# A change to a kernel

A Trainium2 kernel in raw Bass. Each change is traced through the code before it is run; then its result is given, and at the end why.

## The inputs

From the reference program:

~~~python
D_MODEL = 2048
BATCH = 1
SEQ = 256
DEPTH = 1
N_MIXERS = 4
GROUP_WIDTH = D_MODEL // N_MIXERS
N_HEADS_GLA = 4
N_HEADS_GDN = 4
N_POOL_GROUPS = 4
N_HEADS_FOX = 4
HEAD_DIM = GROUP_WIDTH // 4
GLA_KEY_DIM = HEAD_DIM // 2
GLA_GATE_RANK = 16
GLA_GATE_TAU = 16.0
GDN_CONV = 4
POOL_WINDOWS = (2, 4, 8, 16)
POOL_GROUP_DIM = GROUP_WIDTH // N_POOL_GROUPS
CHUNK = 64
FOX_BLOCK = 128
D_FF = 256 * int(math.ceil(8 * D_MODEL / 3 / 256))
FFN_CONV = 3
EPS = 1e-6
IN_SPLITS = (
    N_HEADS_GLA * GLA_KEY_DIM,
    N_HEADS_GLA * GLA_KEY_DIM,
    GROUP_WIDTH,
    GROUP_WIDTH,
    GLA_GATE_RANK,
    3 * GROUP_WIDTH,
    GROUP_WIDTH,
    N_HEADS_GDN,
    N_HEADS_GDN,
    GROUP_WIDTH,
    GROUP_WIDTH,
    GROUP_WIDTH,
    GROUP_WIDTH,
    N_HEADS_FOX,
)
IN_WIDTH = sum(IN_SPLITS)
SPLIT_IDX = tuple(sum(IN_SPLITS[:i + 1]) for i in range(len(IN_SPLITS) - 1))
HEAD_DIM_2 = 64
NSA_HEADS = 16
NSA_KV_HEADS = 2
NSA_HPG = NSA_HEADS // NSA_KV_HEADS
NEG = -1e30
def setup_inputs(seed=0):
    out = dict(first_inputs(seed))
    for name, value in second_inputs(seed + 1).items():
        if name != "x":
            out[name + "_2"] = value
    return out
def setup_inputs(seed=0):
    import zlib
    import numpy as np
    out = dict(_drawn_inputs(seed))
    spreads = {}
    factors = {'gla_w_lr': 3.4,
     'gla_b_lr': 8.0,
     'gla_norm': 4.491,
     'gdn_a_log': 6.163,
     'gdn_norm': 5.134,
     'pool_scale': 3.726,
     'fox_f_bias': 116.848,
     'ffn_conv_b': 8.0,
     'attn_norm_2': 7.218,
     'cmp_pos_k_2': 8.0,
     'sinks_2': 38.136,
     'ffn_norm_2': 41.7,
     'final_norm_2': 22.082,
     'cmp_pos_v_2': 8.0}
    for name, (base, spread) in spreads.items():
        noise = np.random.default_rng([zlib.crc32(name.encode()), seed]).standard_normal(out[name].shape)
        drawn = base * np.exp(spread * noise) if base else spread * noise
        out[name] = jnp.asarray(drawn.astype(out[name].dtype))
    for name, factor in factors.items():
        out[name] = (out[name] * factor).astype(out[name].dtype)
    return out
~~~

## The kernel

This version passes the check below. Parts that the changes do not touch are left out, as marked.

~~~python
from contextlib import ExitStack
import concourse.bass as bass
import numpy as np
from concourse import mybir
ALU = mybir.AluOpType
ACT = mybir.ActivationFunctionType
F32 = mybir.dt.float32
I32 = mybir.dt.int32
U32 = mybir.dt.uint32
X_AXIS = mybir.AxisListType.X
P = 128
T = 256
NT = T // P
D = 2048
KT = D // P
NB = 512
SLOTS = 4
KS = KT // SLOTS
HD = 128
DK = 64
CH = 64
# ... lines 22 to 26 left out
POOL_U, FOX_Q, FOX_K, FOX_V, FOX_F, W1 = 3608, 4120, 4632, 5144, 5656, 5660
QA, KC, VC, KSL, VSL, KW, VW, GATE, QB, KB, VB, W2 = 0, 1024, 1152, 1280, 1408, 1536, 1664, 1792, 1840, 2864, 2992, 3120
NCMP = 15
# ... lines 30 to 36 stand in the diff
VEC = {
    "norm_mix": (0, 0, 16), "norm_ffn": (0, 16, 16), "attn_norm": (0, 32, 16), "ffn_norm2": (0, 48, 16),
# ... lines 39 to 45 left out
def tables():
# ... lines 47 to 49 left out
    cols = {}
# ... lines 51 to 85 left out
    at, off = {}, 0
    for name, c in cols.items():
        at[name] = (off, c.shape[1])
        off += c.shape[1]
    return at, np.concatenate([np.asarray(c, np.float32) for c in cols.values()], axis=1)
TAB_AT, TAB = tables()
STEPS = {
# ... lines 93 to 96 left out
    "gdn_act": (("gdn_beta", 1), ("gdn_alog", 1), ("conv0", 1), ("conv_silu", 1), ("qk_sq", 1), ("qk_root", 1), ("gdn_ecum", 1),
# ... lines 98 to 104 stand in the diff
        self.eng, self.at, self.own, self.n, self.turn = eng, at, own, {}, None
    def __call__(self, ins, name=None, wait=True):
# ... lines 107 to 109 left out
        if wait:
            turn = self.turn * self.per[name] if self.turn is not None and self.per[name] != 1 else self.turn
            self.eng.wait_ge(*self.at(name, self.n[name] if self.turn is None else turn + self.n[name]))
    def begin(self, i, **per):
        self.per, self.turn, self.before = per, i, dict(self.n)
    def end(self, turns):
        for name, n in self.n.items():
            passed = n - self.before.get(name, 0)
            assert passed == self.per.get(name, 0), (name, passed)
            self.n[name] = n + (turns - 1) * passed
        self.turn = None
def build(nc, a, out, scratch, dbg):
    ctx = ExitStack()
    sb = lambda n, s, d=F32: ctx.enter_context(nc.sbuf_tensor(n, s, d))
    sems = {}
    def sem(name):
        name = STEP_OF[name][0] if name in STEP_OF else name
        if name not in sems:
            sems[name] = ctx.enter_context(nc.semaphore(name))
        return sems[name]
    def at(name, n):
        return sem(name), n + STEP_OF[name][1] if name in STEP_OF else n
    tab = sb("tab", [P, TAB.shape[1]])
    tb = lambda name, w=None: tab[:, TAB_AT[name][0]:TAB_AT[name][0] + (w or TAB_AT[name][1])]
    ident = tb("ident")
    ones = tb("ones")
    vrows = sb("vrows", [P, 4, P])
    vcols = sb("vcols", [P, 4, P])
    vc = lambda name, k=0, n=1: vcols[:, VEC[name][0], VEC[name][1] + k:VEC[name][1] + k + n]
    small = sb("small", [P, 4 + 4 + 4 + 16])
    x = sb("x", [P, NT, D])
    ring = sb("ring", [P, SLOTS, KS, NB])
    hT = sb("hT", [P, KT, T])
    yT = sb("yT", [P, KT, T])
    xs = yT[:].rearrange("p k t -> p (k t)").rearrange("p (t d) -> p t d", t=NT)
# ... lines 145 to 152 stand in the diff
    ps = ctx.enter_context(nc.psum_tensor("ps", [P, 8, NB], F32))
    flat_proj = proj[:].rearrange("p t n -> p (t n)")
    def carve(base, sizes):
        views, off = {}, 0
        for name, shape in sizes.items():
            n = int(np.prod(shape))
            v = base[:, off:off + n]
            if len(shape) == 2:
                v = v.rearrange("p (a b) -> p a b", b=shape[1])
            elif len(shape) == 3:
                v = v.rearrange("p (a b c) -> p a b c", b=shape[1], c=shape[2])
            views[name] = v
            off += n
        assert off <= base.shape[1], (off, base.shape)
        return views
# ... lines 168 to 170 left out
    pool = carve(hT[:].rearrange("p k t -> p (k t)"), {"u": (4, T + 16), "w": (4, T + 16), "w2": (4, T + 16), "pw": (4, P), "w_lr": (1, T)})
# ... lines 172 to 178 stand in the diff
        "v": (4, 512), "att": (2, T), "qe": (2, T), "ke": (2, T), "ke_tok": (8, P), "state": (2, P)})
# ... lines 180 to 193 left out
    ffn = carve(arena[:], {"y": (1, NB), "y2": (2, NB), "gate": (4, T), "act": (2, 4, T)})
# ... lines 195 to 203 left out
    hst = carve(vrows[:].rearrange("p a b -> p (a b)"), {
        "w2": (2, P), "gate": (6, 16), "max": (NU, 2), "sum": (NU, 2), "sink": (NU, 2), "esink": (NU, 2), "hb": (1, 2)})
# ... lines 206 to 212 stand in the diff
    PICKS = HEADS * TOP
# ... lines 214 to 222 left out
    ROWS = len(row_slots)
# ... lines 224 to 230 left out
    def _(sp):
        def load(name, dst, src):
            sp.dma_start(dst, src).then_inc(sem(name), 16)
# ... lines 234 to 246 stand in the diff
                   "pool_scale": "pool_scale", "conv01": "ffn_conv_w", "pos_k": "cmp_pos_k_2", "pos_v": "cmp_pos_v_2",
                   "conv2": "ffn_conv_w", "conv_b": "ffn_conv_b", "b_mod1": "b_mod", "b_mod2": "b_mod"}[name]
            skip = {"conv2": 88, "b_mod2": 48}.get(name, 0)
# ... lines 250 to 273 stand in the diff
                load("gla_v_in", gla["v"][CH * half:CH * (half + 1), c, :],
                     proj[CH * (c % 2):CH * (c % 2 + 1), c // 2, GLA_V:GLA_V + 512])
        stream(w1v["w_out"], BLK["out1"], 4, 0)
        sp.wait_ge(*at("x_done", 1))
# ... lines 278 to 297 left out
        sp.wait_ge(*at("bias_saved", 16))
# ... lines 299 to 301 left out
        for t in range(NT):
            sp.wait_ge(*at("out_row", t + 1))
            sp.dma_start(out[0, P * t:P * (t + 1), :], x[:, t]).then_inc(sem("out_saved"), 16)
# ... lines 305 to 312 stand in the diff
        N = T + 16
# ... lines 314 to 317 left out
        pool_eng.wait_ge(g0, n0)
# ... lines 319 to 328 left out
        for n in range(16):
# ... lines 330 to 336 left out
            plink(pool_eng.tensor_tensor(d, d, qv, ALU.mult), "pair_q", wait=False)
        for phase, table in enumerate((a["peer_u_2"], a["peer_v_2"])):
            for t in range(NT):
                pool_eng.wait_ge(*at("experts", t + 1))
                base = PICKS * (NT * phase + t)
                with pool_eng.Fori(0, PICKS // (2 * ROWS)) as i:
                    for half in range(2):
# ... lines 344 to 353 stand in the diff
    def _(act):
        link = Chain(act, at, "act_chain")
        act.wait_ge(*at("c_in", 16))
        act.activation(c_col[:], c_col[:], ACT.Silu).then_inc(sem("cond"), 1)
        act.wait_ge(*at("vec_T", 1))
        turned = ps[:, 7, :].rearrange("p (a b) -> p a b", b=P)
        act.copy(vcols[:, 0:3, 0:120], turned[:, 0:3, 0:120]).then_inc(sem("vcols"), 1)
        act.copy(vcols[:, 3, 0:32], turned[:, 3, 0:32]).then_inc(sem("vcols"), 1)
        def norm(n, scaled=True):
# ... lines 363 to 370 left out
            act.activation(xs[:, 1], x[:, 1], ACT.Copy, scale=stat[:, 7:8]).then_inc(sem("xs_act"), 1)
        def norm_cols(n, scale, shift):
            for g in range(0, 8, 2):
                act.wait_ge(*at("hT_turned", n * 8 + g + 1))
                for k in range(2):
                    f = 2 * g + k
# ... lines 377 to 394 stand in the diff
        act_turn = lambda ins: ins.then_inc(sem("turn_act"), 1)
        def log1p_exp(n, e, out):
# ... lines 397 to 402 stand in the diff
        act.wait_ge(*at("fox_max", 1))
# ... lines 404 to 426 left out
        for b in range(2):
            act.wait_ge(*at("ke_turned", b + 1))
            act.copy(gla["ke_tok"][0:CH, 4 * b:4 * b + 4, :], ps[0:CH, 5 + b, :].rearrange("p (n d) -> p n d", d=P)).then_inc(sem("ke_tok"), 1)
        for n in range(16):
# ... lines 431 to 436 stand in the diff
                act.activation(sq[:, NB * j:NB * (j + 1)], ps[:, 6 + j, :], ACT.Square).then_inc(sem("o_sq"), 1)
# ... lines 438 to 480 left out
        for lv in range(1, len(LEVELS)):
            act.wait_ge(*at("inv_x", lv))
            act.copy(flat("X")[:, 0:NB], ps[:, 4, :])
            act.copy(flat("X")[:, NB:2 * NB], ps[:, 5, :]).then_inc(sem("inv_x_out"), 1)
        act.wait_ge(*at("gdn_w", 1))
        act.copy(flat("wT")[:, 0:NB], ps[:, 6, :])
        act.copy(flat("wT")[:, NB:2 * NB], ps[:, 7, :]).then_inc(sem("gdn_w_out"), 1)
        head_norm(1, gdn["sq"].rearrange("p a b -> p (a b)")[:, 0:1024])
        def residual_evac(blk, ev):
            for i in range(4):
# ... lines 491 to 497 stand in the diff
        norm(1)
        norm_cols(1, mod_col[:, 48:64], mod_col[:, 32:48])
        act.wait_ge(*at("ffn_credit", 1))
        with act.Fori(0, 11) as i:
            act.wait_ge(*at("unit_used", i * 8 + SLOTS * (BLK["up"] + 1)))
            act.wait_ge(*at("up_free", i + 1))
            for f in range(4):
                act.activation(ffn["gate"][:, f, :], ps[:, f, 0:T], ACT.Identity, scale=vcols[:, 2, bass.ds(i * 4 + f, 1)],
                               bias=vcols[:, 2, bass.ds(i * 4 + (44 + f), 1)]).then_inc(sem("conv_tap2"), 1)
            act.wait_ge(*at("gate_free", i + 2))
            act.activation(ffn["gate"], ffn["gate"], ACT.Silu).then_inc(sem("gate_silu"), 1)
# ... lines 509 to 511 left out
        with act.Fori(2, DOWN - 1, 2) as i:
            for par in range(2):
                act.wait_ge(*at("unit_used", i * SLOTS + SLOTS * (BLK["down"] - 1 + par)))
                act.copy(ffn["act"][:, par], act_store[:, bass.ds(i * 4 + 4 * par, 4), :]).then_inc(sem("staged"), 1)
        act.wait_ge(*at("unit_used", SLOTS * (BLK["down"] + DOWN - 2)))
        act.copy(ffn["act"][:, 0], act_store[:, 4 * (DOWN - 1):4 * DOWN, :]).then_inc(sem("staged"), 1)
        act.wait_ge(*at("x_done", 2))
        norm(2, scaled=False)
        act.wait_ge(*at("x_done", 3))
# ... lines 521 to 528 stand in the diff
        for m in range(2):
            act.wait_ge(*at("cmp_hid", m + 1))
            act.wait_ge(*at("cmp_hb", m + 1))
            act.activation(hyb["hid"][:, m, :], ps[:, 2 + m, 0:30], ACT.Gelu_apprx_tanh, bias=hst["hb"][:, 0, m:m + 1]).then_inc(sem("cmp_gelu"), 1)
# ... lines 533 to 582 left out
# ... lines 583 to 610 stand in the diff
            for g in range(8):
                if g >= 4:
                    pe.wait_ge(sem("hT_vec" if g % 2 else "hT_act"), n * 4 + (g - 4) // 2 + 1)
                for k in range(2):
                    for t in range(NT):
                        f = 2 * g + k
                        ins = pe.transpose(ps[:, g % 4, (NT * k + t) * P:(NT * k + t + 1) * P], xs[:, t, P * f:P * (f + 1)], ident)
# ... lines 618 to 641 stand in the diff
                pe.wait_ge(*turn_taken(g - 4))
            for k in range(tiles):
                for t in range(NT):
# ... lines 645 to 654 stand in the diff
        pe.matmul(ps[:, 4, 4:8], ones, lf[:, 0:4], start=False, stop=True, skip_group_check=True).then_inc(sem("fox_cum"), 1)
        pe.wait_ge(*at("fox_cum_out", 1))
        for h in range(4):
            for t in range(NT):
                ins = pe.transpose(ps[:, 5 + h // 2, (NT * (h % 2) + t) * P:(NT * (h % 2) + t + 1) * P],
                                   fox["cum"][:, 0, 4 * t + h:4 * t + h + 1].to_broadcast([P, P]), ident)
# ... lines 661 to 666 stand in the diff
                pe.wait_ge(*at("fox_logit", h - 1))
            pe.matmul(ps[:, bank, 0:P], fox["q"][:, h, 0:P], fox["k"][:, h, 0:P], start=True, stop=True)
            pe.matmul(ps[:, bank, P:3 * P], fox["q"][:, h, P:T], fox["k"][:, h, :], start=True, stop=True).then_inc(sem("fox_score"), 1)
        def fox_values(h):
            bank = (4, 7)[h % 2]
# ... lines 672 to 680 left out
        for h in range(4):
# ... lines 682 to 686 left out
            if h >= 1:
# ... lines 688 to 694 stand in the diff
            ins = pe.matmul(ps[:, 5 + g // 2, T * (g % 2):T * (g % 2 + 1)], pool["pw"][:, g, :], src[:, g, 16:T + 16], start=True, stop=True)
        ins.then_inc(sem("pool_y"), 1)
# ... lines 697 to 703 stand in the diff
# ... lines 704 to 713 left out
        for n in range(16):
# ... lines 715 to 717 left out
            dst = ps[:, 4 + g, 0:T].rearrange("p (c t) -> p c t", c=4)[:, :, t0:CH]
            pe.wait_ge(*at("pair_q", n + 1))
            for s in range(8):
                key = 8 * sblk + s
# ... lines 722 to 727 stand in the diff
        for c in range(4):
            for h in range(4):
                g, r = h // 2, slice(CH * (h % 2), CH * (h % 2) + CH)
                dst = ps[:, 6 + h % 2, T * g + CH * c:T * g + CH * (c + 1)]
# ... lines 732 to 849 left out
                    pe.wait_ge(sem(f"slot{s}"), i * 32 + 16 * (BLK["up"] + m + 1))
# ... lines 851 to 854 left out
                    ins.then_inc(sem("unit_used"), 1)
        pe.wait_ge(*at("gate_free", 12))
        pe.wait_ge(*at("up_free", 12))
        def down_group(i, j, par, start, stop):
            pe.wait_ge(*at("staged", i + (j + 1)))
            for s in range(SLOTS):
                pe.wait_ge(sem(f"slot{s}"), i * 16 + 16 * (BLK["down"] + j + 1))
# ... lines 862 to 865 left out
                ins.then_inc(sem("unit_used"), 1)
# ... lines 867 to 872 left out
# ... lines 873 to 880 stand in the diff
# ... lines 881 to 899 left out
        def score(i, g, u):
# ... lines 901 to 904 left out
            off = P * (1 - t)
# ... lines 906 to 971 left out
                pe.wait_ge(sem(f"slot{s}"), i * 16 + 16 * (BLK["wq"] + 1))
# ... lines 973 to 976 left out
                ins.then_inc(sem("unit_used"), 1)
# ... lines 978 to 985 left out
# ... lines 986 to 993 stand in the diff
            vec.wait_ge(*at("root", n + 1))
            vec.reciprocal(stat[:, 6:8], stat[:, 4:6]).then_inc(sem("rstd"), 1)
            vec.wait_ge(*at("rstd", n + 1))
            if scaled:
                vec.tensor_scalar(xs[:, 0], x[:, 0], stat[:, 6:7], None, ALU.mult).then_inc(sem("xs_vec"), 1)
        def norm_cols(n, scale, shift):
            for g in range(1, 8, 2):
                vec.wait_ge(*at("hT_turned", n * 8 + g + 1))
                for k in range(2):
                    f = 2 * g + k
                    bank = ps[:, g % 4, T * k:T * (k + 1)]
                    if shift is not None:
                        ins = vec.tensor_scalar(hT[:, f, :], bank, scale[:, f:f + 1], shift[:, f:f + 1], ALU.mult, ALU.add)
                    else:
# ... lines 1008 to 1055 stand in the diff
        vec_turn = lambda ins, wait=False: link(ins, "turn_vec", wait)
        z2 = fox["z"][:, 0, :].rearrange("p (t h) -> p t h", t=NT)
        link(vec.tensor_tensor(z2, proj[:, :, FOX_F:FOX_F + 4], small[:, 0:4].unsqueeze(1).to_broadcast([P, NT, 4]), ALU.add))
        link(vec.scalar_tensor_tensor(out=fox["e"], in0=fox["z"], scalar=-1.0, in1=fox["z"], op0=ALU.mult, op1=ALU.max), "abs_z")
        for j in range(2):
            vec_turn(vec.tensor_copy(fox["k"][:, 2 * j:2 * j + 2, :], taken(FOX_T + 2 + j).rearrange("p (h t) -> p h t", h=2)))
# ... lines 1062 to 1067 stand in the diff
        link(vec.tensor_copy(fox["cum"][:, 0, :], ps[:, 4, 0:8]), "fox_cum_out")
# ... lines 1069 to 1076 left out
        for h in range(4):
            bank = (4, 7)[h % 2]
# ... lines 1079 to 1105 left out
        link(vec.scalar_tensor_tensor(out=gla["e"], in0=gla["z"], scalar=-1.0, in1=gla["z"], op0=ALU.mult, op1=ALU.max), "abs_z")
        vec.wait_ge(*at("ln_z", 2))
        link(vec.scalar_tensor_tensor(out=gla["z"], in0=gla["z"], scalar=0.0, in1=gla["e"], op0=ALU.min, op1=ALU.subtract))
# ... lines 1109 to 1172 left out
        link(vec.scalar_tensor_tensor(out=gdn["e"], in0=gdn["z"], scalar=-1.0, in1=gdn["z"], op0=ALU.mult, op1=ALU.max), "abs_z")
# ... lines 1174 to 1182 left out
        link(vec.scalar_tensor_tensor(out=gdn["z"], in0=gdn["z"], scalar=0.0, in1=gdn["g"], op0=ALU.max, op1=ALU.add))
        vec.wait_ge(*at("gdn_alog", 1))
        link(vec.scalar_tensor_tensor(out=by_tile(gsm("g")), in0=by_tile(gsm("z")), scalar=-1.0,
                                      in1=gdn["decay"].to_broadcast([P, NT, 4]), op0=ALU.mult, op1=ALU.mult), "gdn_g")
# ... lines 1187 to 1201 left out
        link(vec.scalar_tensor_tensor(out=q4, in0=q4, scalar=HD ** -0.5, in1=gdn["sq"][:, 0:4, :], op0=ALU.mult, op1=ALU.mult), "qk_norm")
# ... lines 1203 to 1229 left out
        link(vec.tensor_tensor(gdn["off"], gdn["LT"], wide("level1"), ALU.mult))
# ... lines 1231 to 1240 left out
            link(vec.tensor_tensor(gdn["off"], gdn["LT"], wide(f"level{LEVELS[lv]}"), ALU.mult), "inv_off")
# ... lines 1242 to 1257 left out
        for c in range(4):
# ... lines 1259 to 1262 left out
            if c < 3:
                vec.wait_ge(*at("gdn_dstate", c + 1))
                vec.wait_ge(*at("gdn_o", c + 1))
                for h in range(4):
                    st, ds = gdn["state"][:, h, :], ps[:, 5, P * h:P * (h + 1)]
# ... lines 1268 to 1274 left out
        vec.memset(stat[:, 13:14], 0.0).then_inc(sem("gate_free"), 1)
        vec.memset(stat[:, 12:13], 0.0).then_inc(sem("up_free"), 1)
        vec.memset(stat[:, 11:12], 0.0).then_inc(sem("ffn_credit"), 1)
        def residual_add(blk, ev, gate):
            for i in range(4):
# ... lines 1280 to 1296 stand in the diff
        norm_cols(1, mod_col[:, 48:64], mod_col[:, 32:48])
# ... lines 1298 to 1301 left out
                ins = vec.scalar_tensor_tensor(out=ffn["gate"][:, f, 1:T], in0=ps[:, f, 0:T - 1], scalar=vcols[:, 1, bass.ds(i * 4 + (44 + f), 1)],
                                               in1=ffn["gate"][:, f, 1:T], op0=ALU.mult, op1=ALU.add)
            link(ins)
            for f in range(4):
                ins = vec.scalar_tensor_tensor(out=ffn["gate"][:, f, 2:T], in0=ps[:, f, 0:T - 2], scalar=vcols[:, 1, bass.ds(i * 4 + f, 1)],
                                               in1=ffn["gate"][:, f, 2:T], op0=ALU.mult, op1=ALU.add)
# ... lines 1308 to 1310 left out
            link(vec.tensor_tensor(act_store[:, bass.ds(i * 4, 4), :], ffn["gate"], ps[:, 4:8, 0:T], ALU.mult), "up_free", wait=False)
# ... lines 1312 to 1316 left out
                ins = vec.tensor_tensor(ffn["y2"][:, t, :], ps[:, 2 * n + t, :], gates[:, 1, r], ALU.mult)
            link(ins)
            link(vec.tensor_tensor(x[:, :, r], x[:, :, r], ffn["y2"], ALU.add), "x_done" if n == 3 else None)
# ... lines 1320 to 1326 left out
        evac(BLK["in2"], 6, p2, W2 - 6 * NB)
# ... lines 1328 to 1335 stand in the diff
                ins = vec.tensor_copy(kv_twice[:, 4 * i + 2 * t:4 * i + 2 * t + 2, :].rearrange("p g (c d) -> p g c d", c=2), src)
# ... lines 1337 to 1360 left out
            link(vec.tensor_scalar(hst["gate"][:, 3 * t, :], hst["gate"][:, 3 * t, :], tb("cmp_valid")[:, t:t + 1], None, ALU.mult))
# ... lines 1362 to 1426 left out
        def choose(t):
# ... lines 1428 to 1452 left out
            link(vec.tensor_tensor(peer["weight"][:, t, :].rearrange("p (h k) -> p h k", h=HEADS), best, best[:, :, 0:1].to_broadcast(many), ALU.subtract))
            link(vec.tensor_copy(best, peer["weight"][:, t, :].rearrange("p (h k) -> p h k", h=HEADS)), "best_shift")
            vec.wait_ge(*at("best_exp", t + 1))
            total = peer["total"][:, 0, HEADS * t:HEADS * (t + 1)]
            link(vec.tensor_reduce(total, best, X_AXIS, ALU.add))
# ... lines 1458 to 1464 stand in the diff
        for t in range(NT):
            choose(t)
        for t in range(NT):
            with vec.Fori(0, PICKS // 16) as i:
                link.begin(i, vec_chain=1, row_used=16)
                for s in range(16):
                    arrived(i, PICKS * t, s)
                    slot = row_slots[s % ROWS]
# ... lines 1473 to 1478 left out
            link(vec.tensor_tensor(peer["weight"][:, t, :], peer["weight"][:, t, :], peer["h"][:, t, :], ALU.mult))
# ... lines 1480 to 1483 left out
                    link(vec.scalar_tensor_tensor(out=x[:, t], in0=row_slots[s % ROWS], scalar=peer["weight"][:, t, bass.ds(i * 16 + s, 1)], in1=x[:, t],
                                                  op0=ALU.mult, op1=ALU.add), "row_used")
# ... lines 1486 to 1493 left out
def kernel(**inputs):
# ... lines 1495 to 1505 left out
    for name, v in arrays.items():
        views[name[3:]] = nc.dram_tensor(name, v.shape, mybir.dt.from_np(v.dtype), kind="ExternalInput").ap()
    out = nc.dram_tensor("out", (1, T, D), F32, kind="ExternalOutput").ap()
    dbg = [nc.dram_tensor(f"dbg{i}", s, F32, kind="ExternalOutput").ap() for i, s in enumerate(DBG)]
    scratch = nc.dram_tensor("bias_rows", (32, 384), F32, kind="Internal").ap()
# ... lines 1511 to 1515 left out
~~~

## The check

Each version is built for the chip and then run in the instruction-level simulator with its race detector on. The run must end, and the outputs must be finite and agree with the reference within bounds. A version can fail by a data race, a semaphore race, a deadlock, NaN or inf, wrong values, a read of memory that it has not written, or a refusal by the build. The simulator fills memory that was never written with NaN and refuses most reads of bytes that still belong to an earlier tile. The race detector takes semaphore waits and drains, with what follows from them, as order. Queue order serves between TensorE's matmuls and transposes, except in the row-tile case below; on another engine it does not order a compute instruction's write after an earlier compute instruction's read, whatever the distance. It also counts as data races, when nothing orders them, two engines on one PSUM bank and 32-partition quadrant, reads included; two matmuls from different row tiles of one tiling mode into one bank and quadrant; and two Pool instructions in which different Q7 cores both read or both write the same 16 partitions, the cores being counted from each operand's start partition. A wait on an engine's compute instruction covers its earlier compute instructions. Most reads of SBUF or PSUM bytes last written under another tensor's name are refused, padding included.

## Change 1, to the kernel above

~~~diff
--- before.py
+++ after.py
@@ -30,7 +30,7 @@
 WINS = (2, 4, 8, 16)
 BLK = {}
 _b = 0
-for _n, _c in (("mod", 24), ("in1", 12), ("out1", 4), ("up", 22), ("down", 11), ("in2", 7), ("out2", 4), ("wq", 4)):
+for _n, _c in (("in1", 12), ("out1", 4), ("up", 22), ("down", 11), ("in2", 7), ("out2", 4), ("wq", 4)):
     BLK[_n] = _b
     _b += _c
 EVB = {"in1": 0, "out1": 12, "in2": 16, "out2": 23}
@@ -98,7 +98,10 @@
                 ("gdn_erows", 1), ("gdn_dT", 1), ("gdn_fac", 1), ("k_scaled", 1), ("inv_out", 1)),
     "gdn_vec": (("gdn_g", 1), ("conv_sum", 1), ("qk_eps", 1), ("gdn_cum_out", 1), ("qk_norm", 2), ("gdn_rows_out", 1), ("kb_out", 2),
                 ("gdn_diff", 1), ("gdn_bg", 1), ("attn_out", 1)),
+    "start_pe": (("vec_T", 1), ("bias_rows_ps", 1), ("mod_sum", 2), ("gate_sum", 4)),
+    "start_act": (("cond", 1), ("vcols", 2), ("gate_out", 4)),
 }
+STEPS |= {f"load{s}": ((f"mod_slot{s}", 12 * 2 * 16), (f"row{s}", 0)) for s in range(4)}
 STEP_OF = {name: (shared, sum(n for _, n in steps[:j])) for shared, steps in STEPS.items() for j, (name, _) in enumerate(steps)}
 class Chain:
     def __init__(self, eng, at, own):
@@ -145,8 +148,6 @@
     gates = sb("gates", [P, 2, D])
     proj = sb("proj", [P, NT, W1])
     c_col = sb("c_col", [P, KT])
-    c_wide = hT[:, 0:KT // 2, :].rearrange("p k t -> p (k t)").rearrange("p (k m) -> p k m", m=P)
-    mod_raw = sb("mod_raw", [P, 64])
     mod_col = sb("mod_col", [P, 64])
     stat = sb("stat", [P, 32])
     arena = sb("arena", [P, 12800])
@@ -172,7 +173,10 @@
     act_store = flat_proj[:, 0:44 * T].rearrange("p (k t) -> p k t", t=T)
     w1v = {n: a[n].rearrange("(k p) n -> p k n", p=P) for n in ("w_in", "w_out", "ffn_w_gate", "ffn_w_up", "w_in_2", "w_out_2", "peer_wq_2")}
     w_mod = a["w_mod"].rearrange("(p k) n -> p k n", k=KT)
-    w_down = a["ffn_w_down"].rearrange("(k p) n -> p k n", p=P)
+    MB = 1024
+    mod = carve(arena[:], {"ring": (4, 2, MB), "acc": (4, MB)})
+    MOD_UNITS = KT // 2
+    gate_pairs = gates[:].rearrange("p g (q b n) -> p (g q) b n", b=2, n=NB)
     w_lr = pool["w_lr"][0:16, 0, :]
     gla = carve(arena[:], {
         "q": (2, T), "k": (2, T), "gate": (4, T), "lr": (1, T), "z": (2, T), "e": (2, T), "b": (2, T), "pair": (2, 2048),
@@ -206,7 +210,7 @@
     kv_twice = yT[:].rearrange("p k t -> p (k t)")[:, 0:20 * P].rearrange("p (s m) -> p s m", m=P)
     TWICE = (KC, VC, KSL, KW, KB)
     rel = sb("rel", [32, 32])
-    bias_rows = arena[0:32, 1024:1024 + 384]
+    bias_rows = arena[0:32, 4 * 3 * MB:4 * 3 * MB + 384]
     KCOL = (KSL, KW, KB)
     VCOL = (VSL, VW, VB)
     HEADS, TOP = 8, 16
@@ -234,13 +238,11 @@
         load("x_in", x[:], a["x"].rearrange("(t p) d -> p t d", p=P))
         load("c_in", c_col[:], a["c"].rearrange("(p k) -> p k", k=KT))
         load("tab_in", tab[:], a["tab"])
-        load("rel_in", rel[:], a["rel_bias_2"])
+        load("tab_in", rel[:], a["rel_bias_2"])
         def slot_load(view, u, s, first, cols, w, turn=0):
             if not first:
                 sp.wait_ge(*at("unit_used", turn + (u + s - SLOTS + 1)))
             sp.dma_start(ring[:, s, :, 0:w], view[:, KS * s:KS * (s + 1), cols]).then_inc(sem(f"slot{s}"), 16)
-        for s in range(SLOTS):
-            slot_load(w_mod, 0, s, True, slice(0, NB), NB)
         for name, (tile, r0, n) in VEC.items():
             src = {"norm_mix": "norm_mix", "norm_ffn": "norm_ffn", "attn_norm": "attn_norm_2", "ffn_norm2": "ffn_norm_2",
                    "gdn_conv": "gdn_conv", "gla_b": "gla_b_lr", "gla_norm": "gla_norm", "gdn_norm": "gdn_norm",
@@ -250,24 +252,25 @@
             load("rows_in", vrows[r0:r0 + n, tile, :], a[src].rearrange("(r c) -> r c", c=P)[skip:skip + n, :])
         for j, (src, n) in enumerate((("fox_f_bias", 4), ("gdn_dt_bias", 4), ("gdn_a_log", 4), ("sinks_2", 16))):
             load("small_in", small[:, 4 * j:4 * j + n], a[src].partition_broadcast(P))
+        sp.wait_ge(*at("gates_zero", 1))
         for g in range(2):
-            load("gate_bias_in", gates[:, g, :], a["b_mod"][(2 + 3 * g) * D:(3 + 3 * g) * D].partition_broadcast(P))
+            load("gate_bias_in", gates[0:1, g, :], a["b_mod"].rearrange("(g n) -> g n", n=D)[2 + 3 * g:3 + 3 * g, :])
         sp.wait_ge(*at("bias_rows", 1))
         sp.dma_start(scratch, bias_rows).then_inc(sem("bias_saved"), 16)
-        with sp.Fori(1, 24) as i:
-            for s in range(SLOTS):
-                slot_load(w_mod, 0, s, False, bass.ds(i * NB, NB), NB, i * SLOTS)
-        def stream(view, blk, n, tail):
-            with sp.Fori(0, n) as i:
+        def stream(view, blk, n, tail, first=0):
+            with sp.Fori(first, n) as i:
                 for s in range(SLOTS):
                     slot_load(view, blk * SLOTS, s, False, bass.ds(i * NB, NB), NB, i * SLOTS)
             if tail:
                 for s in range(SLOTS):
                     slot_load(view, (blk + n) * SLOTS, s, False, slice(n * NB, n * NB + tail), tail)
-        stream(w1v["w_in"], BLK["in1"], 11, W1 - 11 * NB)
+        sp.wait_ge(*at("mod_used", 3 * MOD_UNITS))
+        for s in range(SLOTS):
+            slot_load(w1v["w_in"], 0, s, True, slice(0, NB), NB)
+        stream(w1v["w_in"], BLK["in1"], 11, W1 - 11 * NB, first=1)
         sp.wait_ge(*at("unit_used", SLOTS * BLK["out1"]))
-        load("w_lr_in", w_lr, a["gla_w_lr"])
-        load("pool_w_in", pool["pw"], a["pool_w"].rearrange("g c d -> c g d"))
+        load("mixer_w_in", w_lr, a["gla_w_lr"])
+        load("mixer_w_in", pool["pw"], a["pool_w"].rearrange("g c d -> c g d"))
         sp.wait_ge(*at("fox_out", 4))
         for half in range(2):
             for c in range(4):
@@ -305,8 +308,19 @@
         sp.wait_ge(*at("out_saved", 32))
     @block.gpsimd
     def _(pool_eng):
-        pool_eng.wait_ge(*at("cond", 1))
-        pool_eng.tensor_copy(c_wide, c_col[:].unsqueeze(2).to_broadcast([P, KT, P])).then_inc(sem("c_wide"), 1)
+        def mod_load(cols, j):
+            pool_eng.dma_start(mod["ring"][:, j % 4], w_mod[:, 2 * j:2 * j + 2, cols]).then_inc(sem(f"mod_slot{j % 4}"), 16)
+        for j in range(4):
+            mod_load(slice(0, MB), j)
+        pool_eng.memset(gates[:], 0.0).then_inc(sem("gates_zero"), 1)
+        for j in range(4, MOD_UNITS):
+            pool_eng.wait_ge(*at("mod_used", j - 3))
+            mod_load(slice(0, MB), j)
+        with pool_eng.Fori(1, 12) as i:
+            for j in range(MOD_UNITS):
+                pool_eng.wait_ge(*at("mod_used", i * MOD_UNITS + (j - 3)))
+                pool_eng.sem_inc(sem("pool_turn"), 1)
+                mod_load(bass.ds(i * MB, MB), j)
         plink = Chain(pool_eng, at, "pool_chain")
         pool_eng.wait_ge(*at("unit_used", SLOTS * BLK["out1"]))
         pu, pw, pw2 = pool["u"], pool["w"], pool["w2"]
@@ -344,10 +358,10 @@
                         pool_eng.wait_ge(*at("row_used", i * (2 * ROWS) + (base + ROWS * half + 1)))
                         pool_eng.tensor_copy(expert_now[:, half, :], expert[:, t, bass.ds(i * (2 * ROWS) + ROWS * half, ROWS)]).then_inc(sem("experts_now"), 1)
                         for s in range(ROWS):
-                            pool_eng.wait_ge(*at("experts", t + 1))
                             if s == 0:
                                 pool_eng.wait_ge(*at("experts_now", i * 2 + (base // ROWS + half + 1)))
                             pool_eng.wait_ge(*at("row_used", i * (2 * ROWS) + (base + ROWS * half + s + 1)))
+                            pool_eng.sem_inc(sem("pool_turn"), 1)
                             pool_eng.indirect_dma_start(row_slots[s], None, table, bass.IndirectOffsetOnAxis(expert_now[:, half, s:s + 1], 0))\
                                     .then_inc(sem(f"row{s}"), 16)
     @block.scalar
@@ -377,18 +391,23 @@
                     ins = act.activation(hT[:, f, :], ps[:, g % 4, T * k:T * (k + 1)], ACT.Identity, scale=scale[:, f:f + 1],
                                          bias=shift[:, f:f + 1] if shift is not None else 0.0)
                 ins.then_inc(sem("hT_act"), 1)
-        def evac(blk, n, dst, tail):
-            with act.Fori(0, n) as i:
-                act.wait_ge(*at("unit_used", i * SLOTS + SLOTS * (blk + 1)))
-                act.copy(dst[:, 0, bass.ds(i * NB, NB)], ps[:, 0, :]).then_inc(sem("evac_act"), 1)
+        def evac(blk, n, dst, tail, tiles=1):
+            def one(turn, cols, b, w):
+                act.wait_ge(*at("unit_used", turn + SLOTS * (blk + b + 1)))
+                pair = 2 * (b % 2)
+                act.copy(dst[:, 0:tiles, cols], ps[:, pair:pair + tiles, 0:w]).then_inc(sem("evac_act"), 1)
+            with act.Fori(0, n // 2) as i:
+                for b in range(2):
+                    one(i * (2 * SLOTS), bass.ds(i * (2 * NB) + b * NB, NB), b, NB)
+            if n % 2:
+                one(0, slice((n - 1) * NB, n * NB), n - 1, NB)
             if tail:
-                act.wait_ge(*at("unit_used", SLOTS * (blk + n + 1)))
-                act.copy(dst[:, 0, n * NB:n * NB + tail], ps[:, 0, 0:tail]).then_inc(sem("evac_act"), 1)
+                one(0, slice(n * NB, n * NB + tail), n, tail)
         act.wait_ge(*at("x_in", 16))
         norm(0)
         act.wait_ge(*at("mod_cols", 1))
         norm_cols(0, mod_col[:, 16:32], mod_col[:, 0:16])
-        evac(BLK["in1"], 11, proj, W1 - 11 * NB)
+        evac(BLK["in1"], 11, proj, W1 - 11 * NB, tiles=2)
         def taken(g):
             act.wait_ge(*at("turned", g + 1))
             return ps[:, g % 4, :]
@@ -397,6 +416,7 @@
             act.wait_ge(*at("abs_z", n + 1))
             link(act.activation(e, e, ACT.Exp, scale=-1.0), "exp_z")
             link(act.activation(out, e, ACT.Ln, bias=1.0), "ln_z")
+        act.wait_ge(*at("mod_used", 12 * MOD_UNITS))
         for j in range(2):
             act_turn(act.activation(fox["q"][:, 2 * j:2 * j + 2, :], taken(FOX_T + j).rearrange("p (h t) -> p h t", h=2), ACT.Copy, scale=HD ** -0.5))
         log1p_exp(0, fox["e"], fox["l"])
@@ -431,6 +451,9 @@
             d = gla["pair"][:, n % 2, 0:32 * (CH - 8 * (n % 8))]
             act.wait_ge(*at("pair_min", n + 1))
             act.activation(d, d, ACT.Exp).then_inc(sem("pair_exp"), 1)
+            if n % 3 == 2 and n < 12:
+                act.wait_ge(*at("gate_sum", n // 3 + 1))
+                act.copy(gate_pairs[:, n // 3], ps[:, 6:8, :]).then_inc(sem("gate_out"), 1)
         def head_norm(m, sq):
             act.wait_ge(*at("mix_o", m + 1))
             for j in range(2):
@@ -491,7 +514,7 @@
                 act.wait_ge(*at("unit_used", SLOTS * (blk + i + 1)))
                 if i or ev > 12:
                     act.wait_ge(*at("added", ev // 23 * 4 + i))
-                act.copy(ffn["y"][:, 0, :], ps[:, 0, :]).then_inc(sem("evac_act"), 1)
+                act.copy(ffn["y"][:, 0, :], ps[:, 2 * (i % 2), :]).then_inc(sem("evac_act"), 1)
         act.wait_ge(*at("mix_out", 4))
         residual_evac(BLK["out1"], EVB["out1"])
         act.wait_ge(*at("x_done", 1))
@@ -521,8 +544,8 @@
         norm(3)
         norm_cols(2, vc("attn_norm", 0, 16), None)
         evac(BLK["in2"], 6, p2, W2 - 6 * NB)
-        act.wait_ge(*at("evac_vec", EVB["out2"] + 1))
-        act.wait_ge(*at("evac_act", EVB["out2"] + 1))
+        act.wait_ge(*at("evac_vec", EVB["out2"] + 2))
+        act.wait_ge(*at("evac_act", EVB["out2"] + 2))
         for t in range(NT):
             act.activation(hst["gate"][:, 3 * t:3 * t + 3, :], p2[:, t, GATE:GATE + 48].rearrange("p (h b) -> p b h", b=3), ACT.Sigmoid)\
                .then_inc(sem("gate_sig"), 1)
@@ -583,28 +606,19 @@
         norm(5, scaled=False)
     @block.tensor
     def _(pe):
-        pe.wait_ge(*at("tab_in", 16))
+        pe.wait_ge(*at("tab_in", 32))
         pe.wait_ge(*at("rows_in", 16 * len(VEC)))
         for j, n in enumerate(VROWS):
             ins = pe.transpose(ps[:, 7, P * j:P * j + n], vrows[0:n, j, :], ident[0:n, 0:n])
         ins.then_inc(sem("vec_T"), 1)
-        pe.wait_ge(*at("rel_in", 16))
         pe.matmul(ps[0:32, 6, 0:384], rel[:], tb("bucket")[0:32, :], start=True, stop=True).then_inc(sem("bias_rows_ps"), 1)
-        pe.wait_ge(*at("c_wide", 1))
-        def mod_block(i, bank, extra):
-            if extra is not None:
-                pe.wait_ge(*at("mod_evac", i - 1))
-            for s in range(SLOTS):
-                pe.wait_ge(sem(f"slot{s}"), i * 16 + 16)
-                for k in range(KS):
-                    ins = pe.matmul(ps[:, bank, :], c_wide[:, KS * s + k, :], ring[:, s, k, :],
-                                    start=(s == 0 and k == 0), stop=(s == SLOTS - 1 and k == KS - 1))
-                ins.then_inc(sem("unit_used"), 1)
-        mod_block(0, 0, None)
-        mod_block(1, 1, None)
-        with pe.Fori(1, 12) as i:
-            mod_block(i * 2, 0, True)
-            mod_block(i * 2 + 1, 1, True)
+        def mod_sums(n):
+            pe.wait_ge(*at("mod_used", (4, 12)[n] * MOD_UNITS))
+            for j in range(32):
+                ins = pe.matmul(ps[:, 7, j:j + 1], mod["acc"].rearrange("p a b -> p (a b)")[:, P * j:P * (j + 1)], ones[:, 0:1], start=True, stop=True)
+            ins.then_inc(sem("mod_sum"), 1)
+        pe.wait_ge(*at("vcols", 2))
+        mod_sums(0)
         def norm_turn(n):
             pe.wait_ge(*at("xs_vec", n + 1))
             pe.wait_ge(*at("xs_act", n + 1))
@@ -618,24 +632,27 @@
                 ins.then_inc(sem("hT_turned"), 1)
             pe.wait_ge(*at("hT_act", n * 4 + 4))
             pe.wait_ge(*at("hT_vec", n * 4 + 4))
-        def project(lhs, blk, ev, n, tail):
-            def one(turn, b, e, w):
-                pe.wait_ge(*at("evac_act", turn + (e + 1)))
-                pe.wait_ge(*at("evac_vec", turn + (e + 1)))
+        def project(lhs, blk, ev, n, tail, by_vec=True):
+            def one(i, step, b, w):
+                pe.wait_ge(*at("evac_act", i * step + (ev + b + 1)))
+                if by_vec:
+                    pe.wait_ge(*at("evac_vec", i * step + (ev + b + 1)))
                 for s in range(SLOTS):
-                    pe.wait_ge(sem(f"slot{s}"), turn * 16 + (b * 16 + 16))
+                    pe.wait_ge(sem(f"slot{s}"), i * (16 * step) + 16 * (blk + b + 1))
                     for k in range(KS):
                         for t in range(NT):
-                            ins = pe.matmul(ps[:, t, 0:w], lhs[:, KS * s + k, P * t:P * (t + 1)], ring[:, s, k, 0:w],
+                            ins = pe.matmul(ps[:, 2 * (b % 2) + t, 0:w], lhs[:, KS * s + k, P * t:P * (t + 1)], ring[:, s, k, 0:w],
                                             start=(s == 0 and k == 0), stop=(s == SLOTS - 1 and k == KS - 1))
                     ins.then_inc(sem("unit_used"), 1)
-            with pe.Fori(0, n) as i:
-                one(i, blk, ev, NB)
+            with pe.Fori(0, n // 2) as i:
+                one(i, 2, 0, NB)
+                one(i, 2, 1, NB)
+            if n % 2:
+                one(0, 0, n - 1, NB)
             if tail:
-                one(0, blk + n, ev + n, tail)
-        pe.wait_ge(*at("mod_evac", 24))
+                one(0, 0, n, tail)
         norm_turn(0)
-        project(hT, BLK["in1"], EVB["in1"], 11, W1 - 11 * NB)
+        project(hT, BLK["in1"], EVB["in1"], 11, W1 - 11 * NB, by_vec=False)
         def turn(g):
             col, w, tiles, _ = TURNS[g]
             if g >= 4:
@@ -645,10 +662,11 @@
                     ins = pe.transpose(ps[0:w, g % 4, (NT * k + t) * P:(NT * k + t + 1) * P],
                                        proj[:, t, col + w * k:col + w * (k + 1)], ident)
             ins.then_inc(sem("turned"), 1)
-        pe.wait_ge(*at("evac_act", EVB["out1"] + 1))
-        pe.wait_ge(*at("evac_vec", EVB["out1"] + 1))
+        pe.wait_ge(*at("evac_act", EVB["out1"] + 2))
+        pe.wait_ge(*at("evac_vec", EVB["out1"] + 2))
         for g in range(FOX_T, GLA_T):
             turn(g)
+        mod_sums(1)
         pe.wait_ge(*at("fox_lf", 1))
         lf = fox["z"][:, 0, :]
         pe.matmul(ps[:, 4, 0:8], tb("tri"), lf, start=True, stop=False, skip_group_check=True)
@@ -661,6 +679,7 @@
         ins.then_inc(sem("fox_rows"), 1)
         for g in range(FOX_T, POOL_T):
             pe.wait_ge(*turn_taken(g))
+        pe.wait_ge(*at("mod_cols", 2))
         for h in range(4):
             bank = (4, 7)[h % 2]
             if h >= 2:
@@ -688,7 +707,7 @@
                 fox_values(h - 1)
         fox_values(3)
         pe.wait_ge(*at("pool_delta", 4))
-        pe.wait_ge(*at("pool_w_in", 16))
+        pe.wait_ge(*at("mixer_w_in", 32))
         pe.wait_ge(*at("fox_pT_out", 4))
         for g in range(4):
             src = (pool["w"], pool["w2"])[g % 2]
@@ -697,7 +716,7 @@
         for g in range(GLA_T, GDN_T):
             turn(g)
         pe.wait_ge(*turn_taken(GLA_T + 4))
-        pe.wait_ge(*at("w_lr_in", 16))
+        pe.wait_ge(*at("mixer_w_in", 32))
         pe.wait_ge(*at("fox_out", 4))
         for g in range(2):
             ins = pe.matmul(ps[:, 4, T * g:T * (g + 1)], w_lr[:, P * g:P * (g + 1)], gla["lr"][0:16, 0, :], start=True, stop=True)
@@ -722,6 +741,13 @@
                 ins = pe.matmul(dst, tb("pick")[:, CH - 1 - key:CH - 1 - key + P], d[:, :, s, :],
                                 start=(key == 0), stop=(key == CH - 1), skip_group_check=True)
             ins.then_inc(sem("pair_used"), 1)
+            if n % 3 == 1 and n < 12:
+                if n // 3:
+                    pe.wait_ge(*at("gate_out", n // 3))
+                for j in range(2):
+                    ins = pe.matmul(ps[:, 6 + j, :], ones, gate_pairs[:, n // 3, j], start=True, stop=True)
+                ins.then_inc(sem("gate_sum"), 1)
+        pe.wait_ge(*at("gate_out", 4))
         pe.wait_ge(*at("gla_att", 2))
         pe.wait_ge(*at("gla_v_in", 16 * 8))
         pe.wait_ge(*at("fox_out", 4))
@@ -873,8 +899,8 @@
         pe.wait_ge(*at("x_done", 2))
         norm_turn(2)
         project(hT, BLK["in2"], EVB["in2"], 6, W2 - 6 * NB)
-        pe.wait_ge(*at("evac_act", EVB["out2"] + 1))
-        pe.wait_ge(*at("evac_vec", EVB["out2"] + 1))
+        pe.wait_ge(*at("evac_act", EVB["out2"] + 2))
+        pe.wait_ge(*at("evac_vec", EVB["out2"] + 2))
         pe.wait_ge(*at("kv_twice", 1))
         for i, bank in enumerate((0, 1, 4, 5, 6)):
             for g in range(2):
@@ -986,8 +1012,8 @@
     @block.vector
     def _(vec):
         link = Chain(vec, at, "vec_chain")
-        vec.memset(stat[:, 14:15], 0.0).then_inc(sem("evac_vec"), 1)
-        vec.memset(stat[:, 15:16], 0.0).then_inc(sem("evac_act"), 1)
+        vec.memset(stat[:, 14:15], 0.0).then_inc(sem("evac_vec"), 2 + EVB["out1"])
+        vec.memset(stat[:, 15:16], 0.0).then_inc(sem("evac_act"), 2)
         def norm(n, scaled=True):
             vec.wait_ge(*at("squares", 2 * n + 2))
             vec.tensor_scalar(stat[:, 2:4], stat[:, 0:2], 1.0 / D, EPS, ALU.mult, ALU.add).then_inc(sem("mean_sq"), 1)
@@ -1008,48 +1034,51 @@
                         ins = vec.tensor_scalar(hT[:, f, :], bank, scale[:, f:f + 1], None, ALU.mult)
                 ins.then_inc(sem("hT_vec"), 1)
         def evac(blk, n, dst, tail):
-            with vec.Fori(0, n) as i:
-                vec.wait_ge(*at("unit_used", i * SLOTS + SLOTS * (blk + 1)))
-                vec.tensor_copy(dst[:, 1, bass.ds(i * NB, NB)], ps[:, 1, :]).then_inc(sem("evac_vec"), 1)
+            def one(turn, cols, b, w):
+                vec.wait_ge(*at("unit_used", turn + SLOTS * (blk + b + 1)))
+                vec.tensor_copy(dst[:, 1, cols], ps[:, 2 * (b % 2) + 1, 0:w]).then_inc(sem("evac_vec"), 1)
+            with vec.Fori(0, n // 2) as i:
+                for b in range(2):
+                    one(i * (2 * SLOTS), bass.ds(i * (2 * NB) + b * NB, NB), b, NB)
+            if n % 2:
+                one(0, slice((n - 1) * NB, n * NB), n - 1, NB)
             if tail:
-                vec.wait_ge(*at("unit_used", SLOTS * (blk + n + 1)))
-                vec.tensor_copy(dst[:, 1, n * NB:n * NB + tail], ps[:, 1, 0:tail]).then_inc(sem("evac_vec"), 1)
+                one(0, slice(n * NB, n * NB + tail), n, tail)
         vec.wait_ge(*at("bias_rows_ps", 1))
         link(vec.tensor_tensor(bias_rows, ps[0:32, 6, 0:384], tb("bias_neg")[0:32, :], ALU.add), "bias_rows")
         norm(0)
-        diag = arena[:, 0:NB].rearrange("p (a b) -> p a b", b=P)
+        acc = mod["acc"].rearrange("p a b -> p (a b)")
+        flat_gates = gates[:].rearrange("p g n -> p (g n)")
+        vec.wait_ge(*at("cond", 1))
+        def mod_blocks(first, n, dst, off, fresh):
+            with vec.Fori(0, n) as i:
+                link.begin(i, vec_chain=MOD_UNITS, mod_used=MOD_UNITS)
+                to = dst[:, bass.ds(i * MB + off, MB)]
+                for j in range(MOD_UNITS):
+                    vec.wait_ge(*at(f"mod_slot{j % 4}", i * 32 + 16 * (2 * first + j // 4 + 1)))
+                    for r in range(2):
+                        w, c = mod["ring"][:, j % 4, r], c_col[:, 2 * j + r:2 * j + r + 1]
+                        if fresh and j == r == 0:
+                            ins = vec.tensor_scalar(to, w, c, None, ALU.mult)
+                        else:
+                            ins = vec.scalar_tensor_tensor(out=to, in0=w, scalar=c, in1=to, op0=ALU.mult, op1=ALU.add)
+                        link(ins, "mod_used" if r else None)
+            link.end(n)
+        def mod_finish(n, bias, weight):
+            vec.wait_ge(*at("mod_sum", n + 1))
+            link(vec.tensor_tensor(mod_col[:, 32 * n:32 * n + 32], ps[:, 7, 0:32], bias, ALU.add))
+            scale = mod_col[:, 32 * n + 16:32 * n + 32]
+            link(vec.scalar_tensor_tensor(out=scale, in0=scale, scalar=1.0, in1=weight, op0=ALU.add, op1=ALU.mult), "mod_cols")
+        mod_blocks(0, 4, acc, 0, True)
+        vec.wait_ge(*at("vcols", 2))
+        mod_finish(0, vc("b_mod1", 0, 32), vc("norm_mix", 0, 16))
+        norm_cols(0, mod_col[:, 16:32], mod_col[:, 0:16])
         vec.wait_ge(*at("gate_bias_in", 32))
-        for half in range(2):
-            with vec.Fori(0, 4) as i:
-                link.begin(i, vec_chain=2, mod_evac=2)
-                for par in range(2):
-                    vec.wait_ge(*at("unit_used", i * 8 + (half * 48 + 4 * par + 4)))
-                    link(vec.tensor_tensor(diag, ps[:, par, :].rearrange("p (a b) -> p a b", b=P),
-                                           ident.unsqueeze(1).to_broadcast([P, 4, P]), ALU.mult))
-                    link(vec.tensor_reduce(mod_raw[:, bass.ds(i * 8 + (half * 32 + 4 * par), 4)], diag, X_AXIS, ALU.add),
-                         "mod_evac")
-            link.end(4)
-            with vec.Fori(0, 2) as i:
-                link.begin(i, mod_evac=2)
-                for par in range(2):
-                    vec.wait_ge(*at("unit_used", i * 8 + (half * 48 + 32 + 4 * par + 4)))
-                    g = gates[:, half, bass.ds(i * 1024 + par * NB, NB)]
-                    link(vec.tensor_tensor(g, ps[:, par, :], g, ALU.add), "mod_evac", wait=False)
-            link.end(2)
-        vec.wait_ge(*at("vcols", 2))
-        vec.wait_ge(*at("mod_evac", 24))
-        link(vec.tensor_tensor(mod_col[:, 0:32], mod_raw[:, 0:32], vc("b_mod1", 0, 32), ALU.add))
-        link(vec.tensor_tensor(mod_col[:, 32:64], mod_raw[:, 32:64], vc("b_mod2", 0, 32), ALU.add))
-        for o, nm in ((16, "norm_mix"), (48, "norm_ffn")):
-            ins = vec.scalar_tensor_tensor(out=mod_col[:, o:o + 16], in0=mod_col[:, o:o + 16], scalar=1.0, in1=vc(nm, 0, 16),
-                                           op0=ALU.add, op1=ALU.mult)
-            ins.then_inc(sem("mod_cols"), 1) if o == 48 else link(ins)
-        vec.wait_ge(*at("mod_cols", 1))
-        norm_cols(0, mod_col[:, 16:32], mod_col[:, 0:16])
-        evac(BLK["in1"], 11, proj, W1 - 11 * NB)
+        mod_blocks(4, 2, flat_gates, 0, False)
+        mod_blocks(6, 4, acc, 0, True)
+        mod_blocks(10, 2, flat_gates, D, False)
         vec.wait_ge(*at("small_in", 64))
-        vec.wait_ge(*at("evac_act", EVB["out1"] + 1))
-        vec.wait_ge(*at("evac_vec", EVB["out1"] + 1))
+        vec.wait_ge(*at("evac_act", EVB["out1"] + 2))
         def taken(g):
             vec.wait_ge(*at("turned", g + 1))
             return ps[:, g % 4, :]
@@ -1062,6 +1091,7 @@
         vec.wait_ge(*at("pool_zero", 3))
         for j in range(2):
             vec_turn(vec.tensor_copy(pool["u"][:, 2 * j:2 * j + 2, 16:T + 16], taken(POOL_T + j).rearrange("p (h t) -> p h t", h=2)))
+        mod_finish(1, vc("b_mod2", 0, 32), vc("norm_ffn", 0, 16))
         vec.wait_ge(*at("ln_z", 1))
         link(vec.scalar_tensor_tensor(out=fox["z"], in0=fox["z"], scalar=0.0, in1=fox["l"], op0=ALU.min, op1=ALU.subtract), "fox_lf")
         vec.wait_ge(*at("fox_cum", 1))
@@ -1280,17 +1310,18 @@
                 r = slice(NB * i, NB * (i + 1))
                 vec.wait_ge(*at("unit_used", SLOTS * (blk + i + 1)))
                 if gate is not None:
-                    link(vec.tensor_tensor(ffn["y2"][:, 1, :], ps[:, 1, :], gate[:, r], ALU.mult), "evac_vec")
+                    link(vec.tensor_tensor(ffn["y2"][:, 1, :], ps[:, 2 * (i % 2) + 1, :], gate[:, r], ALU.mult), "evac_vec")
                     link(vec.tensor_tensor(x[:, 1, r], x[:, 1, r], ffn["y2"][:, 1, :], ALU.add))
                 else:
-                    link(vec.tensor_tensor(x[:, 1, r], x[:, 1, r], ps[:, 1, :], ALU.add), "evac_vec")
-                vec.wait_ge(*at("evac_act", ev + i + 2))
+                    link(vec.tensor_tensor(x[:, 1, r], x[:, 1, r], ps[:, 2 * (i % 2) + 1, :], ALU.add), "evac_vec")
+                vec.wait_ge(*at("evac_act", ev + i + 3))
                 y = ffn["y"][:, 0, :]
                 if gate is not None:
                     y = ffn["y2"][:, 0, :]
                     link(vec.tensor_tensor(y, ffn["y"][:, 0, :], gate[:, r], ALU.mult))
                 link(vec.tensor_tensor(x[:, 0, r], x[:, 0, r], y, ALU.add), "added")
-        link.n["evac_vec"] = EVB["out1"] + 1
+        link.n["evac_vec"] = EVB["out1"] + 2
+        vec.wait_ge(*at("gate_out", 4))
         residual_add(BLK["out1"], EVB["out1"], gates[:, 0, :])
         link(vec.memset(stat[:, 10:11], 0.0), "x_done")
         norm(1)
@@ -1328,8 +1359,8 @@
         for k, name in enumerate(("att_exp", "att_turned", "att_pT", "att_pv", "att_out")):
             vec.memset(stat[:, 17 + k:18 + k], 0.0).then_inc(sem(name), 1)
         link.n["att_out"] = 1
-        vec.wait_ge(*at("evac_act", EVB["out2"] + 1))
-        vec.wait_ge(*at("evac_vec", EVB["out2"] + 1))
+        vec.wait_ge(*at("evac_act", EVB["out2"] + 2))
+        vec.wait_ge(*at("evac_vec", EVB["out2"] + 2))
         for i, col in enumerate(TWICE):
             for t in range(NT):
                 src = p2[:, t, col:col + 2 * DK].rearrange("p (g d) -> p g d", g=2).unsqueeze(2).to_broadcast([P, 2, 2, DK])
@@ -1458,7 +1489,7 @@
             link(vec.reciprocal(total, total))
             link(vec.tensor_tensor(peer["weight"][:, t, :].rearrange("p (h k) -> p h k", h=HEADS), best, total.unsqueeze(2).to_broadcast(many), ALU.mult))
         def arrived(i, base, s):
-            vec.wait_ge(sem(f"row{s % ROWS}"), i * 32 + 16 * (base // ROWS + s // ROWS + 1))
+            vec.wait_ge(*at(f"row{s % ROWS}", i * 32 + 16 * (base // ROWS + s // ROWS + 1)))
         for s in range(ROWS):
             link(vec.memset(stat[:, 25:26], 0.0), "row_used")
         vec.wait_ge(*at("score_out", 8))
~~~

### Trace

1. The hunks, in order.
- BLK loses "mod", so "in1" becomes block 0 of `unit_used` and `slot{s}`.
- STEPS gains start_pe, start_act and load0..3.
- `c_wide`, `mod_raw` and `w_down` go. `mod` ring and acc are carved from arena, and `bias_rows` moves.
- SP: `tab_in` now covers two loads, gate bias goes into one partition, w_mod streaming goes, and the first in1 loads follow `mod_used` 24.
- Pool: issues w_mod DMAs, clears gates, and bumps `pool_turn`.
- Act: evacuates both in1 tiles and alternates bank pairs. It waits for `mod_used` 96 and copies gate sums.
- PE: `mod_sums`, paired `project`, and gate sums in banks 6 and 7.
- Vector: the modulation product, new evac seeds, and parity banks in the residual.
- Peer rows: `arrived` goes through `at`.

2. Arena space. The ring is 4\*2\*1024 = 8192 columns and acc 4096, together 12288. `bias_rows` takes 12288..12671, inside 12800. It touches neither ring nor acc.

3. Pool loads against the vector. Unit j goes to slot j%4. For j=4 the wait is `mod_used` 1, so unit 0 is used. In the loop at i=1, j=0 the wait is 8-3=5, so units 0..4 are done and slot 0 (unit 4) is free. At i=11, j=7 the wait is 92, for unit 91, the previous tenant of slot 3. The vector waits `i * 32 + 16 * (2 * first + j // 4 + 1)`. First trip: 16. Block 6 (first=6, i=0), j=5: 16\*14=224, which is the 14th load of slot 1. Last: first=10, i=1, j=7: 32+16\*22=384, the 24th load. The next load of a slot is issued only after its use, so two DMAs never share a pending count. `row{s}` starts at offset 384 = 12\*2\*16, which agrees.

4. Chain counts. Each j gives one `vec_chain` (r=0) and one `mod_used` (r=1), 8 of each per turn as declared. Turns 4+2+4+2 give 96. Each in-place accumulation is waited before the next, so the same-engine read-after-write hazard that the Trainium skill describes for VectorE is closed.

5. Values. `w_mod` puts row 16p+k at partition p, and `c_col` has the same layout. Blocks 0..3 are columns 0..4095 (shift, scale), 4..5 the first gate, 6..9 the second shift and scale, 10..11 the second gate. `b_mod2` skips 48 rows of 128 = 6144, the start of block 6. `mod_sums` contracts acc's 128 columns with a one-column rhs, giving mod_col[:, j] for chunk j. Each matmul has start=True and stands alone. The Trainium skill's PSUM page says the clear touches bits, not data, so earlier columns of bank 7 survive.

6. Is bank 7 free for `mod_sums(0)`? Act reads the transposes there, and `pe.wait_ge(*at("vcols", 2))` closes it (start_act 3 = cond + 2). The vector waits start_pe 3, met only by the first sum. acc is overwritten by blocks 6..9 only after `mod_finish(0)` waited for that sum. `mod_sums(1)` waits `mod_used` 96, later than the vector's first read of bank 7. The fox heads reuse bank 7 only after `mod_cols` 2.

7. Gates. Pool memset, `gates_zero`, SP bias row, `gate_bias_in` 32, vector adds: ordered. Partition 0 carries the bias once and `ones` sums all partitions. PE reads gates after its `mod_used` 96 wait. Sums occur at n=1,4,7,10 with indices 0..3, copies at n=2,5,8,11. Act at n=2 waits for sum 1, issued at PE's n=1, whose exponent act already did. PE at n=4 waits for `gate_out` 1, done by act at n=2. No cycle. The output stage in banks 6 and 7 follows `gate_out` 4, and the vector's residual waits for 4 as well.

8. Were banks 6 and 7 still being read at n=1? Act's `ke_tok` copies from banks 5 and 6 precede its pair exponents in program order. Bank 7's fox values are before PE's `fox_out` 4. The PE lines between (704 to 717) are left out, so any other user there cannot be checked.

9. Bank pairs. evac_act is seeded with 2. in1 block 0 waits 1, block 1 waits 2, block 2 waits 3 (block 0 evacuated, same pair). The odd block b=10 waits 11, hence nine evacuations, blocks 0..8, where block 8 is pair 0's former tenant. Tail b=11 waits 12, which covers block 9. After in1 the value is 14 = EVB["out1"]+2. evac_vec is seeded with 14, matching an in1 without vector evacuation. Out1 block 2 waits 15 on both, so out1 block 0 is evacuated.

10. Is out2's odd base 23 a fault? Its block 0 waits 24, which omits in2's last block 22, also pair 0. PE has already waited 25 on both semaphores before `kv_twice`, so block 22 is evacuated. Block 2 waits 26, meaning 24 evacuations, out2 block 0 included. It closes. `evac_act` in the residual: ev+i+3 = 2+ev+(i+1), consistent for both.

11. SP. The first four in1 loads reach an untouched ring; stream starts at 1 and waits unit_used s+1, the right former tenant. `mod_used` 24 comes from the first four vector blocks, which need only Pool loads, so there is no cycle. `tab_in` 32 and `mixer_w_in` 32 are full counts.

12. Does fox data overwrite acc while PE still sums? Act begins q after `mod_used` 96, and the vector writes z, e and k, while `mod_sums(1)` reads arena columns 8192..12287 with no order against the vector's writes. The fox carve is left out. If q, k, z, e and l lie below 8192 nothing overlaps; the printed lines show no overlap.

13. `bias_rows` is read by an SP DMA. In1 loads follow it on the same queue, and the Trainium skill's DMA page says that on one engine's queue a completed later descriptor implies earlier reads finished. The later arena writers wait on evacuations of those loads.

14. Builder points. `then_inc(..., 14)` on a memset: the Trainium skill lists compute semaphores as incrementing by 1. No printed line shows a larger engine increment refused or accepted, so this stays a risk. `w_down` may have had a user in the left-out SP lines; none is printed. `sem_inc` on `pool_turn` has no waiter. The removed inner `experts` wait repeats the one at the loop head. DMA shapes and the two-bank Act read are legal.

15. Weighing. Every count, bank parity and order in printed lines closes. The riskiest access is the gate sum into banks 6 and 7, closed by the pair exponent wait chain, `fox_out` 4 and `gate_out`. Next are fox writes beside acc and the increments of 14 and 2. No fault follows from the printed code, so the forecast is a pass.

Verdict before the run: it passes the check (chance of passing: 74 in 100).

### Result

The version passed the check.

## Why change 1 passed

A near version failed with a data race:

~~~text
RaceCondition: Single-core race (core 0)
WRITE(arena) without proper synchronization with prior op READ(arena) which is DVE instruction #201, but this WRITE is only synchronized with DVE instructions through #80.
[cut]
~~~

From that version to this one:

~~~diff
--- before.py
+++ after.py
@@ -417,4 +417,5 @@
             link(act.activation(e, e, ACT.Exp, scale=-1.0), "exp_z")
             link(act.activation(out, e, ACT.Ln, bias=1.0), "ln_z")
+        act.wait_ge(*at("mod_used", 12 * MOD_UNITS))
         for j in range(2):
             act_turn(act.activation(fox["q"][:, 2 * j:2 * j + 2, :], taken(FOX_T + j).rearrange("p (h t) -> p h t", h=2), ACT.Copy, scale=HD ** -0.5))
~~~

In the near version, nothing before act's first `fox["q"]` copy ensures that arena has stopped being the modulation product's workspace. Vector uses `mod["acc"]` there until its 80th `mod_used` and reads `mod["ring"]` until its 96th. Act's `taken` waits only for `turned`. PE issues those turns after in1, which needs `hT_vec` 4 from `norm_cols(0)`. With `by_vec=False` and `evac_vec` seeded to 14, neither in1 nor PE's wait for `EVB["out1"] + 2` needs a vector evacuation. `mod_sums(1)` waits for 96, but PE issues it after the fox turns.

The near version's message fits this. Counting vector compute instructions from 1 gives 2 seeds, 1 bias row, 3 in `norm(0)`, 64 in blocks 0 to 3, 2 in `mod_finish(0)` and 8 in `norm_cols(0)`, total 80. Blocks 4 to 11 add 128, so #201 falls in the last block (its ninth instruction, j=4, r=0), a read of ring slot 0. The message does not name the WRITE, but the only line added is a wait on act directly before the `fox["q"]` copies, so the race was on a write that this wait orders; the first such write in act's queue is the `fox["q"]` copy. `act.wait_ge(*at("mod_used", 12 * MOD_UNITS))` makes act wait for all 96 units.

The deciding rule comes from the message: a write needs synchronization with an earlier read by another engine. The Trainium skill's overview agrees that engines run unordered without a semaphore.

The trace in hindsight. The forecast was right. Step 12 came nearest: it cites act's `mod_used` 96, but weighs only PE's acc reads and never asks what the wait protects in the ring. Step 15 ranks the gate sums first instead.

False: step 5, "contracts acc's 128 columns": the contraction runs over the 128 partitions, and the columns become output partitions. Step 11, "comes from the first four vector blocks": 24 = 3\*8, the first three. The same step says that these blocks "need only Pool loads": vector also waits first for PE's `bias_rows_ps` and act's `squares`, `root` and `cond`.

Steps 8 and 12 rested on left-out lines; the pass settles both for the simulator. It also shows that the build takes the increments of 14 and 2 and that no missing `w_down` breaks it; the chip's view of those increments was not run.

To carry over. When a change lets one engine's long computation run beside another phase and share its buffer, trace the first write by each other engine back to a wait that covers the last read, and recheck paths whose semaphores were seeded in advance.
